# A change to a kernel

A Trainium2 kernel in Tile. Each change is traced through the code before it is run; then its result is given, and at the end why.

## The inputs

From the reference program:

~~~python
D_MODEL = 1024
BATCH = 1
SEQ = 512
DEPTH = 2
GRID_W = 64
CTX_LEN = 256
FOUR_GROUPS = 4
FOUR_GC = D_MODEL // 8
FOUR_WIDTH = FOUR_GROUPS * FOUR_GC
NA_HEADS = 8
NA_HEAD_DIM = D_MODEL // 16
NA_WIDTH = NA_HEADS * NA_HEAD_DIM
NA_WIN_ROWS = 8
NA_WIN_COLS = 16
POOL_SIZES = (2, 4, 8, 16)
POOL_GC = D_MODEL // len(POOL_SIZES)
MLP_HIDDEN = 4 * D_MODEL
N_MOD = 6
RMS_EPS = 1e-6
N_EVEN = (DEPTH + 1) // 2
N_ODD = DEPTH // 2
kernel_name = "hybrid_fnet_natten_pool_dit_block"
_drawn_inputs = setup_inputs
def setup_inputs(seed: int = 0) -> dict:
    key = jax.random.key(seed)
    ks = jax.random.split(key, 20)
    f32 = jnp.float32
    n = lambda k, s: jax.random.normal(k, s, f32)
    return {
        "x": n(ks[0], (BATCH, SEQ, D_MODEL)),
        "c": n(ks[1], (BATCH, D_MODEL)),
        "ctx": n(ks[2], (BATCH, CTX_LEN, D_MODEL)),
        "c_ctx": n(ks[3], (D_MODEL,)),
        "w_mod": n(ks[4], (DEPTH, D_MODEL, N_MOD * D_MODEL)) * D_MODEL ** -0.5,
        "b_mod": n(ks[5], (DEPTH, N_MOD * D_MODEL)) * 0.02,
        "norm1_g": 1.0 + 0.02 * n(ks[6], (DEPTH, D_MODEL)),
        "norm2_g": 1.0 + 0.02 * n(ks[7], (DEPTH, D_MODEL)),
        "w_in_even": n(ks[8], (N_EVEN, D_MODEL, FOUR_WIDTH + 3 * NA_WIDTH)) * D_MODEL ** -0.5,
        "w_four": n(ks[9], (N_EVEN, FOUR_GROUPS, FOUR_GC, FOUR_GC)) * FOUR_GC ** -0.5,
        "q_norm_g": 1.0 + 0.02 * n(ks[10], (N_EVEN, NA_HEAD_DIM)),
        "k_norm_g": 1.0 + 0.02 * n(ks[11], (N_EVEN, NA_HEAD_DIM)),
        "rpb": 0.1 * n(ks[12], (N_EVEN, NA_HEADS, 2 * NA_WIN_ROWS - 1, 2 * NA_WIN_COLS - 1)),
        "w_out_even": n(ks[13], (N_EVEN, FOUR_WIDTH + NA_WIDTH, D_MODEL)) * (FOUR_WIDTH + NA_WIDTH) ** -0.5,
        "w_pool": n(ks[14], (N_ODD, len(POOL_SIZES), POOL_GC, POOL_GC)) * POOL_GC ** -0.5,
        "pool_scale": 1.0 + 0.1 * n(ks[15], (N_ODD, D_MODEL)),
        "w_mlp1": n(ks[16], (DEPTH, D_MODEL, MLP_HIDDEN)) * D_MODEL ** -0.5,
        "w_mlp2": n(ks[17], (DEPTH, MLP_HIDDEN, D_MODEL)) * MLP_HIDDEN ** -0.5,
    }
def setup_inputs(seed=0):
    import zlib
    import numpy as np
    out = dict(_drawn_inputs(seed))
    spreads = {}
    factors = {'norm1_g': 6.137, 'norm2_g': 2.75, 'q_norm_g': 8.0, 'k_norm_g': 8.0, 'rpb': 8.0}
    for name, (base, spread) in spreads.items():
        noise = np.random.default_rng([zlib.crc32(name.encode()), seed]).standard_normal(out[name].shape)
        drawn = base * np.exp(spread * noise) if base else spread * noise
        out[name] = __import__('jax').numpy.asarray(drawn.astype(out[name].dtype))
    for name, factor in factors.items():
        out[name] = (out[name] * factor).astype(out[name].dtype)
    return out
~~~

## The kernel

This version passes the check below. Parts that the changes do not touch are left out, as marked.

~~~python
from contextlib import ExitStack
import numpy as np
import concourse.bass as bass
import concourse.tile as tile
from concourse import mybir
from concourse._compat import with_exitstack
F32 = mybir.dt.float32
F32R = mybir.dt.float32r
AF = mybir.ActivationFunctionType
ALU = mybir.AluOpType
AX = mybir.AxisListType
PSUM = bass.MemoryType.PSUM
DRAM = bass.MemoryType.DRAM
P = 128
D = 1024
KT = D // P
N = 512
L = 256
H = 8
HID = 4096
HALF = 256
EPS = 1e-6
NEG = -1.0e30
C_ID = 0
C_ONE = 128
C_MASK = 256
C_W = 400
BANDS = [(0, 0, 120), (112, 120, 232), (224, 232, 344), (336, 344, 456), (384, 456, 512)]
BAND_W = 288
@with_exitstack
def body(ctx: ExitStack, tc: tile.TileContext, x, c, cx, c_ctx, w_mod, b_mod, norm1_g, norm2_g,
# ... lines 32 to 34 left out
    cp = ctx.enter_context(tc.tile_pool(name="cp", bufs=1))
    tp = ctx.enter_context(tc.tile_pool(name="tp", bufs=4))
    pp = ctx.enter_context(tc.tile_pool(name="pp", bufs=1, space=PSUM))
    dp = ctx.enter_context(tc.tile_pool(name="dp", bufs=1, space=DRAM))
    PB = {"s": 3, "t": 2, "m": 3}
    uid = [0]
    def nm(s):
        uid[0] += 1
        return f"{s}_{uid[0]}"
    def small(s, w):
        return cp.tile([P, w], F32, tag=nm("c" + s), name=nm(s))
    def tmp(s, w, bufs=4):
        return tp.tile([P, w], F32, tag=f"{s}{w}", name=nm(s), bufs=bufs)
    def bank(tag, s):
        return pp.tile([P, 512], F32, tag=tag, name=nm(s), bufs=PB[tag])
    class Slots:
        def __init__(self, stack, name, sizes):
            self.p = stack.enter_context(tc.tile_pool(name=name, bufs=1))
            self.sizes = sizes
        def __call__(self, tag, s, dt=F32, shape=(P, 512)):
            return self.p.tile(list(shape), dt, tag=tag, name=nm(s), bufs=self.sizes[tag])
    pe = [0.0]
    jobs = []
    def later(fn, after=0.0):
        jobs.append((pe[0] + after, fn))
    def tick():
        for i, (t, fn) in enumerate(jobs):
            if t <= pe[0]:
                jobs.pop(i)
                fn()
                break
        W.beat()
    def flush():
        while jobs:
            jobs.pop(0)[1]()
    def split(src, hi, lo, eng=None):
        nc.scalar.copy(hi, src)
        (eng or nc.vector).tensor_tensor(lo, src, hi.bitcast(F32), op=ALU.subtract)
    def mm3(ps, lh, ll, rh, rl, start, stop):
        nc.tensor.matmul(ps, lh, rh, start=start, stop=False)
        nc.tensor.matmul(ps, lh, rl, start=False, stop=False)
        nc.tensor.matmul(ps, ll, rh, start=False, stop=stop)
        pe[0] += 3 * ps.shape[-1] / 2400.0
    hp = ctx.enter_context(tc.tile_pool(name="hp", bufs=1))
    HT = hp.tile([P, KT, N], F32, name="h")
    hT = [HT[:, k, :] for k in range(KT)]
    sil = small("sil", 16)
    mv = {}
    class Feed:
        def __init__(self, nr):
            self.nr = nr
            self.raws = Slots(ctx, "wr", {"wr": nr})
            self.items, self.loaded, self.out = [], 0, 0
            self.wait = {"w": [], "m": []}
            self.last, self.gap = 0.0, 2.5
            self.halves, self.ready = [], {}
            self.fin = None
        def pool(self, stack, name, nh):
            self.halves.append([Slots(stack, name, {"wh": nh, "wl": nh}), nh])
        def w(self, key, src, a, b):
            self.items.append(["w", key, src, (P, a, b), None, 0.0])
        def m(self, l, v):
            for k in range(KT):
                src = w_mod[l, P * k:P * (k + 1), D * v:D * (v + 1)].unsqueeze(1)
                yield ["m", (l, v, k), src, (P, 1, D), None, 0.0]
        def load(self, n=None):
            while self.loaded < len(self.items) and self.out < self.nr and (n is None or n > 0):
                it = self.items[self.loaded]
                it[4] = self.raws("wr", "wr", shape=it[3])
                nc.sync.dma_start(it[4], it[2])
                it[5] = pe[0]
                self.wait[it[0]].append(it)
                self.loaded += 1
                self.out += 1
                if n is not None:
                    n -= 1
        def one(self, kind, auto=True, eng=None):
            if not self.wait[kind]:
                return False
            _, key, _, shape, raw, _ = it = self.wait[kind][0]
            if kind == "w":
                room = [h for h in self.halves if h[1] > 0]
                if not room:
                    return False
                h = max(room, key=lambda e: e[1])
                h[1] -= 1
                hi, lo = h[0]("wh", "wh", F32R, shape), h[0]("wl", "wl", F32R, shape)
                split(raw, hi, lo, eng)
                self.ready[key] = (hi, lo, h)
            else:
                self.mac(key, raw)
            it[4] = None
            self.wait[kind].pop(0)
            self.out -= 1
            if auto:
                self.load()
            return True
        def beat(self):
            for kind in ("w", "m"):
                if self.wait[kind] and pe[0] - self.wait[kind][0][5] > 4.0:
                    if kind == "w":
                        self.one("w")
                    elif self.wait["m"][0][1][2] == 0 and self.fin:
                        pass
                    elif pe[0] - self.last > self.gap:
                        self.one("m")
                        self.last = pe[0]
        def get(self, key):
            while key not in self.ready:
                r = self.one("w") or self.one("m")
                assert r, key
            return self.ready[key][0:2]
        def done(self, key):
            self.ready.pop(key)[2][1] += 1
        def mac(self, key, w):
            l, v, k = key
            if k == 0:
                if self.fin:
                    self.finish()
                self.acc = tp.tile([P, D], F32, tag="macc", name=nm("macc"), bufs=1)
                nc.vector.tensor_scalar(self.acc, w[:, 0, :], sil[:, k:k + 1], None, op0=ALU.mult)
            else:
                nc.vector.scalar_tensor_tensor(self.acc, w[:, 0, :], sil[:, k:k + 1], self.acc, op0=ALU.mult, op1=ALU.add)
            if k == KT - 1:
                self.fin = (l, v)
                later(lambda: self.fin == (l, v) and self.finish(), 3.5)
        def finish(self):
            (l, v), self.fin = self.fin, None
            ps = bank("t", "pmv")
            for g in range(4):
                nc.tensor.matmul(ps[32 * g:32 * g + 32, 0:256], ones[:, 0:32], self.acc[:, 256 * g:256 * g + 256],
                                 start=True, stop=True, tile_position=(0, 32 * g))
            ms = tp.tile([P, 256], F32, tag="ms", name=nm("ms"), bufs=2)
            nc.vector.tensor_copy(ms, ps[:, 0:256])
            later(lambda: self.columns(l, v, ms), 1.5)
        def columns(self, l, v, ms):
            pt = bank("t", "pmvt")
            for b in range(2):
                nc.tensor.transpose(pt[:, 128 * b:128 * b + 128], ms[:, 128 * b:128 * b + 128], ident)
            r = small(f"mv{l}{v}", 8)
            nc.vector.tensor_tensor(r.rearrange("p (g b) -> p g b", g=4),
                                    pt[:, 0:256].rearrange("p (b g e) -> p g b e", b=2, g=4)[:, :, :, 0],
                                    bcol(l, v).rearrange("p (g b) -> p g b", g=4), op=ALU.add)
            if v == 4:
                nc.vector.scalar_tensor_tensor(r, r, 1.0, g2col[l], op0=ALU.add, op1=ALU.mult)
            if v == 1:
                nc.vector.scalar_tensor_tensor(r, r, 1.0, g1col[l], op0=ALU.add, op1=ALU.mult)
            if (l, v) == (1, 2):
                nc.vector.tensor_tensor(r, r, psc, op=ALU.mult)
            mv[l, v] = r
    W = Feed(4)
    W.pool(ctx, "wx", 5)
    O = Slots(ctx, "ox", {"o": 10})
    mix = ctx.enter_context(ExitStack())
    A = Slots(mix, "ax", {"a": 22})
    ph1 = mix.enter_context(ExitStack())
    B = Slots(ph1, "bx", {"b": 27, "ft": 1})
    wif = w_in[0].rearrange("(k p) n -> p k n", p=P)
    wof = w_out[0].rearrange("(k p) n -> p k n", p=P)
    def in_piece(name, col, q):
        W.w((name, q), wif[:, 2 * q:2 * q + 2, col:col + 512], 2, 512)
# ... lines 196 to 200 left out
    def some(src, n):
        for _ in range(n):
            if src:
                W.items.append(src.pop(0))
    for q in range(4):
        in_piece("kc", 1024, q)
# ... lines 207 to 215 left out
    for hf in range(2):
# ... lines 217 to 224 left out
    kc = cp.tile([P, C_W], F32, name="kc")
    nc.sync.dma_start(kc, kconst)
    ident = kc[:, C_ID:C_ID + P]
    ones = kc[:, C_ONE:C_ONE + P]
    rb = B("b", "rb", shape=(96, P))
    xn = [[B("b", "xn") for _ in range(2)] for _ in range(4)]
    for t in range(4):
        for hf in range(2):
# ... lines 233 to 235 left out
    def chunk_load(j):
        res = []
        for q in range(4):
            for v in range(2):
                t = A("a", "wm", shape=(P, 2, 256))
                nc.sync.dma_start(t, w_mod[0, 256 * q:256 * (q + 1), D * v + 256 * j:D * v + 256 * (j + 1)].rearrange(
                    "(k p) n -> p k n", p=P))
                res.append(t)
        return res
    ch = [chunk_load(0)]
    W.load(2)
    ch.append(chunk_load(1))
    W.load(2)
    eps = small("eps", 1)
    nc.vector.memset(eps, EPS)
    sst = B("b", "sst", shape=(P, KT, 32))
    nc.gpsimd.memset(sst, 0.0)
    pc = bank("t", "pcol")
    nc.tensor.transpose(pc[:, 0:32], ra, ident[0:32, 0:32])
# ... lines 255 to 258 left out
    nc.scalar.activation(se, ca[:, 0:16], AF.Exp, scale=-1.0)
    nc.vector.tensor_scalar(se, se, 1.0, None, op0=ALU.add)
    nc.vector.reciprocal(se, se)
    warm = small("warm", 1)
# ... lines 263 to 265 left out
    def rstd_cols(ss, n, w):
        r = tmp("rcol", n)
        nc.scalar.activation(r, ss, AF.Sqrt, bias=eps, scale=1.0 / w)
        nc.vector.reciprocal(r, r)
        return r
    def rows(r, n):
        ps = bank("t", "prow")
        for j in range(n):
            nc.tensor.transpose(ps[:, j * P:(j + 1) * P], r[:, j:j + 1].to_broadcast([P, P]), ident)
        return ps
    def nat_rstd(tiles):
        n = len(tiles)
        ss = tp.tile([P, 2, n], F32, tag=f"ssn{n}", name=nm("ssn"), bufs=1)
        for t in range(n):
            for hf in range(2):
                sq = B("b", "sq")
                nc.scalar.activation(sq, tiles[t][hf], AF.Square, accum_out=ss[:, hf, t:t + 1])
        nc.vector.tensor_tensor(ss[:, 0, :], ss[:, 0, :], ss[:, 1, :], op=ALU.add)
        return rstd_cols(ss[:, 0, :], n, D)
    for t in range(4):
# ... lines 286 to 295 left out
    def bcol(l, v):
        return cb[:, 48 * l + 8 * v:48 * l + 8 * v + 8]
# ... lines 298 to 300 left out
    def make_nt(n):
        for _ in range(n):
            nt.append(B("b", "nt"))
            nc.vector.tensor_tensor(nt[-1], hT[len(nt) - 1], rx, op=ALU.mult)
    make_nt(2)
    md = [cp.tile([P, 2, 2, 2], F32, name=f"md{j}") for j in range(4)]
    def mod_sum(j):
        wv = ch[j]
        ps = bank("t", "pmod")
        for m in range(4):
            for g in range(4):
                v, k = g % 2, 2 * m + g // 2
                nc.tensor.matmul(ps[32 * g:32 * g + 32, 0:256], sst[:, k, :], wv[2 * m + v][:, k % 2, :],
                                 start=(m == 0), stop=(m == 3), tile_position=(0, 32 * g))
        ms = tp.tile([P, 256], F32, tag="ms", name=nm("ms"), bufs=2)
        nc.vector.tensor_copy(ms, ps[:, 0:256])
        return ms
    def mod_cols(j, ms):
        pt = bank("t", "pmodt")
        for b in range(2):
            nc.tensor.transpose(pt[:, 128 * b:128 * b + 128], ms[:, 128 * b:128 * b + 128], ident)
        t = md[j]
        v = pt[:, 0:256].rearrange("p (b g e) -> p b g e", b=2, g=4)
        nc.vector.tensor_tensor(t, v[:, :, 0:2, 0:2], cb[:, 0:16].rearrange("p (v b) -> p b v", v=2)[:, 2 * j:2 * j + 2, :]
                                .unsqueeze(3).to_broadcast([P, 2, 2, 2]), op=ALU.add)
        nc.vector.tensor_tensor(t, t, v[:, :, 2:4, 0:2], op=ALU.add)
        nc.vector.scalar_tensor_tensor(t[:, :, 1, :], t[:, :, 1, :], 1.0,
                                       g1col[0][:, 2 * j:2 * j + 2].unsqueeze(2).to_broadcast([P, 2, 2]),
                                       op0=ALU.add, op1=ALU.mult)
    def md_cols(k, e):
        t = md[k // 2]
        return t[:, k % 2, 1, e:e + 1], t[:, k % 2, 0, e:e + 1]
    def to_tiles(ap):
        return ap.rearrange("p (i r c) -> p i r c", i=4, r=8)
    def from_grid(ap):
        return ap.rearrange("p (r i c) -> p i r c", r=8, i=4)
    uh, ul = [None] * KT, [None] * KT
    def make_u(k):
        sc, sh = md_cols(k, 0)
        uh[k], ul[k], u = B("b", "uh", F32R), B("b", "ul", F32R), B("b", "u")
        nc.scalar.activation(to_tiles(uh[k]), from_grid(nt[k]), AF.Identity, bias=sh, scale=sc)
        nc.vector.tensor_scalar(to_tiles(u), from_grid(nt[k]), sc, sh, op0=ALU.mult, op1=ALU.add)
        nc.vector.tensor_tensor(ul[k], u, uh[k].bitcast(F32), op=ALU.subtract)
    def u_mm(ps, piece, k, t):
        hi, lo = piece
        ts = slice(t * P, (t + 1) * P)
        mm3(ps, uh[k][:, ts], ul[k][:, ts], hi[:, k % 2, :], lo[:, k % 2, :], k == 0, k == KT - 1)
    kps = [bank("m", "pk"), bank("m", "pk"), bank("m", "pk"), bank("s", "pk")]
    vps = [bank("s", "pv"), bank("s", "pv")]
    cn = [[None, None], [None, None]]
    def after_mod(j):
        make_u(2 * j)
        if j:
            W.one("w", False)
        make_u(2 * j + 1)
        W.one("w", False)
    mod_cols(0, mod_sum(0))
    W.one("w", False, nc.gpsimd)
    ch.append(chunk_load(2))
    after_mod(0)
    W.load(2)
    make_nt(6)
    def step(j, between=None):
        kp = W.get(("k", j))
        if j == 0:
            for a, b in ((uh, 0), (ul, 0), (uh, 1)):
                for t in range(4):
                    nc.tensor.matmul(kps[t], a[0][:, t * P:(t + 1) * P], kp[b][:, 0, :], start=(a is uh and b == 0),
                                     stop=False)
        else:
            for t in range(4):
                u_mm(kps[t], kp, 2 * j, t)
        if between:
            between(0)
        if j < 3:
            ms = mod_sum(j + 1)
            if j == 0:
                ch.append(chunk_load(3))
        for t in range(4):
            u_mm(kps[t], kp, 2 * j + 1, t)
            if t == 0 and j < 3:
                mod_cols(j + 1, ms)
            if between and t % 2:
                between(1 + t // 2)
        W.done(("k", j))
        vp = W.get(("v", j))
        for k in (2 * j, 2 * j + 1):
            for t in range(2):
                u_mm(vps[t], vp, k, t)
            if between:
                between(3 + k % 2)
        if j < 3:
            after_mod(j + 1)
# ... lines 394 to 396 left out
        for hf in range(2):
# ... lines 398 to 417 left out
    def head_squares(pss):
        res = [A("a", "hsq") for _ in pss]
        for sq, ps in zip(res, pss):
            nc.scalar.activation(sq, ps, AF.Square)
        return res
    def head_sums(sqs):
        n = len(sqs)
        ss = tmp("hss", n * H, 2)
        for t, sq in enumerate(sqs):
            nc.vector.tensor_reduce(ss[:, t * H:(t + 1) * H], sq.rearrange("p (h d) -> p h d", h=H), axis=AX.X, op=ALU.add)
        return rstd_cols(ss, n * H, 64)
    def head_rstd(pss):
        return head_sums(head_squares(pss))
    def heads(ap):
        return ap.rearrange("p (h d) -> p h d", d=64)
    def normed(dst, ps, r, t):
        nc.vector.tensor_tensor(heads(dst), heads(ps), r[:, t * H:(t + 1) * H].unsqueeze(2).to_broadcast([P, H, 64]),
                                op=ALU.mult)
    def stacked(ps, r, t):
        kn = B("b", "kn")
        normed(kn, ps, r, t)
        res = []
        for a in range(2):
            s = O("o", "ks", F32R, (P, 4, 2, 64))
            src = heads(kn)[:, 4 * a:4 * a + 4, :]
            nc.scalar.copy(s[:, :, 0, :], src)
            nc.gpsimd.tensor_tensor(s[:, :, 1, :], src, s[:, :, 0, :].bitcast(F32), op=ALU.subtract)
            res.append(s)
        return res
    kT = [None] * H
    kcT = [None] * H
    def k_columns(h):
        ps = bank("t", "pkt")
        for t in range(4):
            s = ks[t][h // 4][:, h % 4].rearrange("p a d -> p (a d)")
            nc.tensor.transpose(ps[:, t * P:(t + 1) * P], s.bitcast(F32), ident)
        kT[h] = A("a", "kT", F32R)
        if h % 2:
            nc.vector.tensor_copy(kT[h], ps)
        else:
            nc.scalar.copy(kT[h], ps)
    def kc_columns(h2):
        ps = bank("t", "pkc")
# ... lines 461 to 474 left out
        ps = bank("t", "pct")
# ... lines 476 to 490 left out
    def uc_b(k2):
        ucl[k2] = B("b", "ucl", F32R, (P, 2, L))
        nc.vector.tensor_tensor(ucl[k2], ucs[k2], uch[k2].bitcast(F32), op=ALU.subtract)
    kss = []
    def context(i):
        if i == 0:
            nc.vector.tensor_copy(rc[:, 0:L], rows(cr, 2)[:, 0:L])
        elif i < 4:
            uc_a(i - 1)
        if i == 3:
            uc_b(0)
            kss.extend(head_squares(kps))
# ... lines 503 to 506 left out
    V = [A("a", "V") for _ in range(4)]
# ... lines 508 to 512 left out
    W.gap = 1e9
# ... lines 514 to 523 left out
    W.gap = 2.0
    for t in range(2):
        nc.scalar.copy(V[2 + t], vps[t])
    dtab = dp.tile([8, 16, 15, 48], F32, name="dtab")
# ... lines 528 to 535 left out
    def c_mm(ps, piece, k, t):
        hi, lo = piece
        ts = slice(t * P, (t + 1) * P)
        mm3(ps, uch[k // 2][:, k % 2, ts], ucl[k // 2][:, k % 2, ts], hi[:, k % 2, :], lo[:, k % 2, :], k == 0, k == KT - 1)
    def ctx_proj(name):
        pss = [bank("m", "pj"), bank("m", "pj")]
        for k in range(KT):
            p = W.get((name, k // 2))
            for t in range(2):
                c_mm(pss[t], p, k, t)
            if k % 2:
                W.done((name, k // 2))
            tick()
        return pss
    Vc = [None] * 2
    for t, ps in enumerate(ctx_proj("v")):
# ... lines 552 to 567 left out
    def channel_tables():
        for dst, e in ((ag, 0), (bg, 1)):
            ps = bank("s", "pab")
            nc.tensor.matmul(ps, ftab[5][:, e * P:(e + 1) * P], w4, start=True, stop=True)
            if e:
                nc.vector.tensor_copy(dst, ps)
            else:
                nc.scalar.copy(dst, ps)
    xoh, xol = [None] * 4, [None] * 4
    def fold(g, ps):
        f, fe, fo = B("b", "f"), B("b", "fe"), B("b", "fo")
        nc.scalar.copy(f.rearrange("p (r i c) -> p r i c", r=8, i=4), ps.rearrange("p (i r c) -> p r i c", i=4, r=8))
        nc.gpsimd.memset(fe[:, 257:384], 0.0)
        nc.gpsimd.memset(fo[:, 0:1], 0.0)
        nc.vector.tensor_tensor(fe[:, 1:256], f[:, 1:256], f[:, 511:256:-1], op=ALU.add)
        nc.vector.tensor_copy(fe[:, 0:257:256], f[:, 0:257:256])
        nc.vector.tensor_tensor(fo[:, 1:256], f[:, 1:256], f[:, 511:256:-1], op=ALU.subtract)
        later(lambda: channels(g, fe, fo), 3.5)
    def channels(g, fe, fo):
        pe_, po = bank("s", "pfe"), bank("s", "pfo")
        for s in range(3):
            nc.tensor.matmul(pe_[:, s * P:(s + 1) * P], fe[:, s * P:(s + 1) * P], ag[:, g * P:(g + 1) * P], start=True, stop=True)
        for s in range(2):
            nc.tensor.matmul(po[:, s * P:(s + 1) * P], fo[:, s * P:(s + 1) * P], bg[:, g * P:(g + 1) * P], start=True, stop=True)
        fa, fs = B("b", "fa"), B("b", "fs")
        nc.scalar.copy(fa[:, 0:384], pe_[:, 0:384])
        nc.vector.tensor_copy(fs[:, 0:256], po[:, 0:256])
        later(lambda: positions(g, fa, fs), 2.0)
    def positions(g, fa, fs):
        pO, pE = bank("s", "pO"), bank("s", "pE")
        for s in range(2):
            nc.tensor.matmul(pO[:, 0:257], fs[:, s * P:(s + 1) * P], ftab[3 + s], start=(s == 0), stop=(s == 1))
        for s in range(3):
            nc.tensor.matmul(pE[:, 0:257], fa[:, s * P:(s + 1) * P], ftab[s], start=(s == 0), stop=(s == 2))
        os_, xo = B("b", "os"), B("b", "xo")
        nc.scalar.copy(os_[:, 0:257], pO[:, 0:257])
        nc.vector.tensor_tensor(xo[:, 0:257], pE[:, 0:257], os_[:, 0:257], op=ALU.subtract)
        nc.vector.tensor_tensor(xo[:, 511:256:-1], pE[:, 1:256], os_[:, 1:256], op=ALU.add)
        xoh[g], xol[g] = O("o", "xoh", F32R), O("o", "xol", F32R)
        split(xo, xoh[g], xol[g])
    for g in range(4):
        ps = bank("m", "pf")
        for k in range(KT):
            hi, lo = W.get(("f", k // 2))
            mm3(ps, hi[:, k % 2, g * P:(g + 1) * P], lo[:, k % 2, g * P:(g + 1) * P], uh[k], ul[k], k == 0, k == KT - 1)
            if g == 3 and k % 2:
                W.done(("f", k // 2))
            if g == 0 and k == 1:
                channel_tables()
            if k % 2:
                tick()
        fold(g, ps)
    def bias_load(h, tb):
        for r in range(8):
            nc.sync.dma_start(tb[16 * r:16 * r + 16, 0:384].rearrange("p (k x) -> p k x", k=8), dtab[h, :, 7 - r:15 - r, :])
    def bias_tables(tb, t1, t2):
        for var, (dst, lo, w) in enumerate(((t2[:, 0:256], 16, 32), (t1[:, 0:384], 0, 48), (t2[:, 256:512], 0, 32))):
            nj = w // 16
            mk = kc[:, C_MASK + 48 * var + lo:C_MASK + 48 * var + lo + w]
            nc.gpsimd.tensor_tensor(
                dst.rearrange("p (j r c) -> p j r c", j=nj, r=8),
                tb[:, 0:384].rearrange("p (r x) -> p r x", x=48)[:, :, lo:lo + w].rearrange("p r (j c) -> p j r c", j=nj),
                mk.rearrange("p (j c) -> p j c", j=nj).unsqueeze(2).to_broadcast([P, nj, 8, 16]), op=ALU.add)
        return [t2[:, 0:256], t1[:, 0:384], t1[:, 0:384], t2[:, 256:512]]
    qn = [None] * 4
    tbl = [None] * H
    for t in range(4):
        ps = bank("m", "pq")
        for k in range(KT):
            u_mm(ps, W.get(("q", k // 2)), k, t)
            if t == 3 and k % 2:
                W.done(("q", k // 2))
            if k % 2:
                tick()
        if t == 2:
            tb = B("b", "tb")
# ... lines 644 to 651 left out
    WIN = [(0, 256), (0, 384), (128, 512), (256, 512)]
    def out_mm(ps, hf, d, ks, src, c0, c1):
        oh, ol = src
        mm = d % 4
        for k in ks:
            hi, lo = W.get(("o", hf, d // 4, k // 2))
            mm3(ps[:, 0:c1 - c0], hi[:, k % 2, mm * P:(mm + 1) * P], lo[:, k % 2, mm * P:(mm + 1) * P],
                oh[k][:, c0:c1], ol[k][:, c0:c1], k == 0, k == 3)
    def add_h(d, ps, gate, c0, c1, p0=0):
        nc.vector.scalar_tensor_tensor(hT[d][:, c0:c1], ps[:, p0:p0 + c1 - c0], gate[:, d:d + 1], hT[d][:, c0:c1],
                                       op0=ALU.mult, op1=ALU.add)
    todo = list(range(KT))
    def out_fill():
        if todo:
            d = todo.pop(0)
            ps = bank("m", "pwo")
            out_mm(ps, 0, d, range(4), (xoh, xol), 0, N)
            if d % 4 == 3:
                for q in range(2):
                    W.done(("o", 0, d // 4, q))
            add_h(d, ps, mv[0, 2], 0, N)
            tick()
    W.gap = 1e9
    out_fill()
    out_fill()
    ph1.close()
    C = Slots(mix, "cx", {"q": 6, "qd": 1, "tb": 1, "t1": 2, "t2": 2, "pw": 6, "pc": 3, "pt": 6, "pu": 6, "ov": 1})
    aoh, aol = [None] * 4, [None] * 4
    qh, ql, st, pts, pvs = [None] * H, [None] * H, [None] * H, [None] * H, {}
    def spread(h):
        qd = C("qd", "qd", shape=(P, 4, 2, 64))
        for t in range(4):
            nc.gpsimd.tensor_copy(qd[:, t], qn[t][:, 64 * h:64 * h + 64].unsqueeze(1).to_broadcast([P, 2, 64]))
        return qd
    def q_high(h, qd):
        ps = bank("t", "pqt")
        for t in range(4):
            nc.tensor.transpose(ps[:, t * P:(t + 1) * P], qd[:, t].rearrange("p a d -> p (a d)"), ident)
        qh[h] = C("q", "qh", F32R)
        nc.scalar.activation(qh[h], ps, AF.Copy, scale=qk)
        return ps
    def q_low(h, ps):
        ql[h] = C("q", "ql", F32R)
        nc.vector.scalar_tensor_tensor(ql[h], ps, qk, qh[h].bitcast(F32), op0=ALU.mult, op1=ALU.subtract)
    def score_mm(ps, h, i, keys):
        qs = slice(i * P, (i + 1) * P)
        nc.tensor.matmul(ps, qh[h][:, qs], keys, start=True, stop=False)
        nc.tensor.matmul(ps, ql[h][:, qs], keys, start=False, stop=True)
        pe[0] += 2 * ps.shape[-1] / 2400.0
    def scores(h, a):
        if a == 0:
            st[h] = ([None] * 4, [None] * 2, tmp("ll", 8, 3))
        pw, pcx, ll = st[h]
        m, mc = tmp("m", 2), tmp("mc", 2)
        ps = bank("m" if a else "s", "psc")
        for b in range(2):
            score_mm(ps[:, b * L:(b + 1) * L], h, 2 * a + b, kcT[h])
        nc.vector.tensor_reduce(mc, ps.rearrange("p (b n) -> p b n", b=2), axis=AX.X, op=ALU.max)
        for b in range(2):
# ... lines 711 to 715 left out
            nc.vector.tensor_tensor_reduce(pw[i][:, 0:hi - lo], sw[:, 0:hi - lo], tbl[h][i], 1.0, mc[:, b:b + 1],
                                           op0=ALU.add, op1=ALU.max, accum_out=m[:, b:b + 1])
        nc.vector.tensor_scalar(m, m, -1.0, None, op0=ALU.mult)
        return ps, m
    def exps(h, a, ps, m):
        pw, pcx, ll = st[h]
        pcx[a] = C("pc", "Pc", shape=(P, 2, L))
        for b in range(2):
            i = 2 * a + b
            nc.scalar.activation(pcx[a][:, b, :], ps[:, b * L:(b + 1) * L], AF.Exp, bias=m[:, b:b + 1],
                                 accum_out=ll[:, 4 + i:5 + i])
        for b in range(2):
            i = 2 * a + b
            w = WIN[i][1] - WIN[i][0]
            nc.scalar.activation(pw[i][:, 0:w], pw[i][:, 0:w], AF.Exp, bias=m[:, b:b + 1], accum_out=ll[:, i:i + 1])
    def reciprocals(h):
        pw, pcx, ll = st[h]
        rl = tmp("rl", 4, 6)
        nc.vector.tensor_tensor(rl, ll[:, 0:4], ll[:, 4:8], op=ALU.add)
        nc.vector.reciprocal(rl, rl)
        st[h] = (pw, pcx, rl)
    def turned(h, groups):
        pw, pcx, _ = st[h]
        for g in groups:
            ps = bank("s" if g == 4 else "t", "pt")
            col, parts = 0, []
            if g < 2:
                for i in range(4):
                    nc.tensor.transpose(ps[:, i * P:(i + 1) * P], pcx[i // 2][:, i % 2, g * P:(g + 1) * P], ident)
                col, parts = 512, [(4 + g, 0, 0, 512)]
            else:
                for j in ((0, 3), (1,), (2,))[g - 2]:
                    qs = [i for i in range(4) if WIN[i][0] <= j * P < WIN[i][1]]
                    parts.append((j, col, qs[0] * P, len(qs) * P))
                    for i in qs:
                        o = j * P - WIN[i][0]
                        nc.tensor.transpose(ps[:, col:col + P], pw[i][:, o:o + P], ident)
                        col += P
            t = C("pt", "PT") if col == 512 else C("pu", "PT", shape=(P, 384))
            if g < 2:
                nc.scalar.copy(t[:, 0:col], ps[:, 0:col])
            else:
                nc.vector.tensor_copy(t[:, 0:col], ps[:, 0:col])
            pts[h] = (pts[h] or []) + [(t,) + p for p in parts]
    def weighted(p, sel):
        if p not in pvs:
            pvs[p] = bank("m", "pv")
        ps = pvs[p]
        n = len(pts[2 * p])
        for s in sel:
            for hd in range(2):
                h = 2 * p + hd
                t, j, cc, q0, w = pts[h][s]
                vv = V[j] if j < 4 else Vc[j - 4]
                nc.tensor.matmul(ps[64 * hd:64 * hd + 64, q0:q0 + w], vv[:, 64 * h:64 * h + 64], t[:, cc:cc + w],
                                 start=(s == 0), stop=(s == n - 1), tile_position=(0, 64 * hd))
            pe[0] += w * 4 / 2400.0
    def sums(p):
        pr = bank("t", "prl")
        for i in range(4):
            for hd in range(2):
                nc.tensor.matmul(pr[64 * hd:64 * hd + 64, i * P:(i + 1) * P],
                                 st[2 * p + hd][2][:, i:i + 1].to_broadcast([P, 64]), ident, start=True, stop=True,
                                 tile_position=(0, 64 * hd))
        return pr
    def finish(p, pr):
        o = C("ov", "o")
        nc.scalar.copy(o, pr)
        nc.vector.tensor_tensor(o, pvs[p], o, op=ALU.mult)
        aoh[p], aol[p] = O("o", "aoh", F32R), O("o", "aol", F32R)
        split(o.rearrange("p (i r c) -> p r i c", i=4, r=8), *[t.rearrange("p (r i c) -> p r i c", r=8, i=4)
                                                               for t in (aoh[p], aol[p])])
    def tables(h):
        tbh = C("tb", "tb", shape=(P, 384))
        bias_load(h, tbh)
        tbl[h] = bias_tables(tbh, C("t1", "t1", shape=(P, 384)), C("t2", "t2"))
    for h in range(2):
        q_low(h, q_high(h, spread(h)))
    qd = spread(2)
    out_fill()
    for s in range(H + 1):
# ... lines 797 to 806 left out
        if s < 3:
            out_fill()
        elif s % 2:
            weighted((s - 3) // 2, range(0, 2))
        else:
            weighted((s - 4) // 2, range(2, 6))
            pr = sums((s - 4) // 2)
        if s >= 1:
            turned(s - 1, range(2, 5))
# ... lines 816 to 819 left out
        if s + 3 < H:
            qd = spread(s + 3)
        if s + 2 < H:
            q_low(s + 2, pq)
        if s < H:
            exps(s, 1, *sb)
        if s == H - 1:
            nc.scalar.activation(warm, eps, AF.Sqrt)
        if pr is not None:
            finish((s - 4) // 2, pr)
        if s >= 3:
            out_fill()
        tick()
    weighted(3, range(0, 2))
    weighted(3, range(2, 6))
    finish(3, sums(3))
    mix.close()
    M = Slots(ctx, "my", {"v": 16, "a": 6, "x": 6, "z": 4, "bd": 1})
    W.pool(ctx, "wy", 3)
    W.gap = 2.5
    def slot_a(s, dt=F32R):
        turn_a.append(turn_a.pop(0))
        return (O("o", s, dt) if turn_a[-1] else M("a", s, dt))
    turn_a = [1, 0, 1, 1, 0, 1, 0, 1, 1, 0, 1, 0, 1, 1, 0, 1]
    def slot_v(s, dt=F32R):
        return M("v", s, dt)
    class Norm:
        def __init__(self, c0, l, v, hi, lo):
            self.c0, self.l, self.v, self.hi, self.lo = c0, l, v, hi, lo
            self.acc, self.sq, self.late = None, None, None
            self.k = 0
        def add(self, d, eng=None):
            src = hT[d][:, self.c0:self.c0 + HALF]
            sq = M("x", "sq")
            nc.scalar.activation(sq[:, 0:HALF], src, AF.Square)
            self.sum_up(eng)
            if self.acc is None:
                self.acc = sq
            else:
                self.sq = sq
        def sum_up(self, eng=None):
            if self.sq is not None:
                (eng or nc.vector).tensor_tensor(self.acc[:, 0:HALF], self.acc[:, 0:HALF], self.sq[:, 0:HALF], op=ALU.add)
                self.sq = None
        def sums(self):
            self.sum_up()
            ps = bank("t", "pss")
            for j in range(2):
                nc.tensor.matmul(ps[:, j:j + 1], self.acc[:, j * P:(j + 1) * P], ones[:, 0:1], start=True, stop=True)
            self.r = rstd_cols(ps[:, 0:2], 2, D)
        def spread(self):
            self.pr = rows(self.r, 2)
        def tile(self, n=1):
            for _ in range(n):
                k = self.k
                if k == KT:
                    return
                self.k += 1
                scale, shift = mv[self.l, self.v], mv[self.l, self.v - 1]
                cs = slice(self.c0, self.c0 + HALF)
                t = M("x", "t")
                nc.vector.scalar_tensor_tensor(t[:, 0:HALF], hT[k][:, cs], scale[:, k:k + 1], self.pr[:, 0:HALF],
                                               op0=ALU.mult, op1=ALU.mult)
                nc.scalar.activation(self.hi[k][:, cs], t[:, 0:HALF], AF.Identity, bias=shift[:, k:k + 1])
                hi = self.hi[k][:, cs].bitcast(F32)
                late, self.late = self.late, None
                if k % 2:
                    u = M("x", "u")
                    nc.gpsimd.tensor_tensor(u[:, 0:HALF], t[:, 0:HALF], hi, op=ALU.subtract)
                    self.late = (k, u)
                else:
                    nc.vector.scalar_tensor_tensor(self.lo[k][:, cs], t[:, 0:HALF], shift[:, k:k + 1], hi,
                                                   op0=ALU.add, op1=ALU.subtract)
                if late:
                    self.low(*late)
                if k == KT - 1 and self.late:
                    self.low(*self.late)
        def low(self, k, u):
            cs = slice(self.c0, self.c0 + HALF)
            nc.scalar.activation(self.lo[k][:, cs], u[:, 0:HALF], AF.Identity, bias=mv[self.l, self.v - 1][:, k:k + 1])
    def half_pieces(hf):
        return (0, HALF) if hf == 0 else (HALF, N)
    def new_norm(l, v, hf, pair):
        return Norm(hf * HALF, l, v, *pair)
    def w1_items(l):
        w1v = w1[l].rearrange("(k p) n -> p k n", p=P)
        w2v = w2[l].rearrange("(c k p) n -> c p k n", p=P, k=KT)
        for c4 in range(4):
            for q in range(4):
                for e in range(2):
                    c0 = c4 * 1024 + q * 256
                    yield ("w1", l, c4, q, e), w1v[:, 4 * e:4 * e + 4, c0:c0 + 256]
            for q in range(4):
                for e in range(2):
                    yield ("w2", l, c4, q, e), w2v[c4, :, 4 * e:4 * e + 4, q * 256:(q + 1) * 256]
    mods = m0 + m1
    for l in range(2):
        for key, src in w1_items(l):
            W.w(key, src, 4, 256)
            some(mods, 1)
        if l == 0:
            wpv = w_pool[0].rearrange("g (k p) n -> p (g k) n", p=P)
            for g2 in range(2):
                W.w(("wp", g2), wpv[:, 4 * g2:4 * g2 + 4, :], 4, 256)
    pair = ([slot_v("vh") for _ in range(KT)], [slot_v("vl") for _ in range(KT)])
    nA, nB = new_norm(0, 4, 0, pair), new_norm(0, 4, 1, pair)
    for hf, own, other in ((0, nA, None), (1, nB, nA)):
        c0, c1 = half_pieces(hf)
        for d in range(KT):
            ps = bank("m", "pwo")
            out_mm(ps, 1, d, range(4), (aoh, aol), c0, c1)
            if hf and d % 4 == 3:
                for q in range(2):
                    W.done(("o", 1, d // 4, q))
            if other and d >= 1:
                if d == 1:
                    other.sums()
                elif d == 2:
                    other.spread()
                else:
                    other.tile(2)
            add_h(d, ps, mv[0, 2], c0, c1)
            own.add(d, hf and nc.gpsimd)
            if hf == 0:
                tick()
            if d == 6:
                W.gap = 1e9
    def act(ps, slot):
        a, a2 = M("x", "a"), M("x", "a2")
        nc.scalar.activation(a, ps, AF.Relu)
        nc.vector.tensor_tensor(a2, a, a, op=ALU.mult)
        th, tl = slot("ah"), slot("al")
        split(a2, th, tl)
        return th, tl
    def mlp(l, v, slot, nB, tile_done, half_done):
        vh, vl = v
        gate = None
        def w1_mm(ps, c4, q, m, c0, c1):
            for k in range(KT):
                hi, lo = W.get(("w1", l, c4, q, k // 4))
                mm3(ps[:, c0:c1], hi[:, k % 4, m * P:(m + 1) * P], lo[:, k % 4, m * P:(m + 1) * P],
                    vh[k][:, c0:c1], vl[k][:, c0:c1], k == 0, k == KT - 1)
                if k == 3 and c1 == N:
                    tick()
        def w2_mm(ps, c4, q, m, ah, c0, c1):
            for k in range(KT):
                hi, lo = W.get(("w2", l, c4, q, k // 4))
                mm3(ps[:, 0:c1 - c0], hi[:, k % 4, m * P:(m + 1) * P], lo[:, k % 4, m * P:(m + 1) * P],
                    ah[k][0][:, c0:c1], ah[k][1][:, c0:c1], k == 0, k == KT - 1)
                if k == 3:
                    tick()
        def free(name, c4, q):
            for e in range(2):
                W.done((name, l, c4, q, e))
        for c4 in range(4):
            ah = []
            first = 0
            if c4 == 0:
                pss = [bank(tg, "pw1") for tg in ("m", "m", "m", "s")]
                for hf in range(2):
                    c0, c1 = half_pieces(hf)
                    for i in range(4):
                        w1_mm(pss[i], c4, i // 2, i % 2, c0, c1)
                        if hf == 0:
                            if i == 0:
                                nB.sums()
                            elif i == 1:
                                nB.spread()
                                nB.tile(2)
                            else:
                                nB.tile(3)
                        else:
                            ah.append(act(pss[i], slot))
                            if i % 2:
                                free("w1", c4, i // 2)
                            tick()
                        if hf:
                            W.gap = 2.0
                first = 2
            for q in range(first, 4):
                for m in range(2):
                    ps = bank("m", "pw1")
                    w1_mm(ps, c4, q, m, 0, N)
                    ah.append(act(ps, slot))
                    if m:
                        free("w1", c4, q)
                    tick()
            if c4 == 3 and half_done:
                for hf in range(2):
                    c0, c1 = half_pieces(hf)
                    for d in range(KT):
                        ps = bank("m", "pw2")
                        w2_mm(ps, c4, d // 2, d % 2, ah, c0, c1)
                        if hf and d % 2:
                            free("w2", c4, d // 2)
                        half_done(hf, d, ps)
            else:
                for d in range(KT):
                    if c4 == 3 and d == KT - 1:
                        for hf in range(2):
                            c0, c1 = half_pieces(hf)
                            ps = bank("m", "pw2")
                            w2_mm(ps, c4, d // 2, d % 2, ah, c0, c1)
                            add_h(d, ps, mv[l, 5], c0, c1)
                            tile_done(d, c0, c1)
                        break
                    ps = bank("m", "pw2")
                    w2_mm(ps, c4, d // 2, d % 2, ah, 0, N)
                    if d % 2:
                        free("w2", c4, d // 2)
                    add_h(d, ps, mv[l, 5], 0, N)
                    if c4 == 3:
                        tile_done(d, 0, N)
                    tick()
    upair = ([slot_v("uh") for _ in range(KT)], [slot_v("ul") for _ in range(KT)]) if False else None
    mixer = {}
    def half_done(hf, d, ps):
        if hf == 0 and d == 0:
            flush()
            mixer["u"] = ([slot_v("uh") for _ in range(KT)], [slot_v("ul") for _ in range(KT)])
            mixer["n"] = [new_norm(1, 1, i, mixer["u"]) for i in range(2)]
        own, other = mixer["n"][hf], mixer["n"][0] if hf else None
        if other and d >= 1:
            if d == 1:
                other.sums()
            elif d == 2:
                other.spread()
            else:
                other.tile(2)
        add_h(d, ps, mv[0, 5], *half_pieces(hf))
        own.add(d, hf and nc.gpsimd)
        if hf == 0 or d < 3:
            tick()
    mlp(0, pair, slot_a, nB, None, half_done)
    uh_, ul_ = mixer["u"]
    uB = mixer["n"][1]
    bd = M("bd", "bd", shape=(P, 4 * BAND_W))
    nc.sync.dma_start(bd, kband)
    gate = mv[1, 2]
    def z_tile(b):
        t0 = BANDS[b][0]
        z = M("z", "z", shape=(P, D))
        for g2 in range(2):
            ps = bank("s", "pz")
            hi, lo = W.get(("wp", g2))
            for e in range(2):
                g = 2 * g2 + e
                for k in range(2):
                    mm3(ps[:, 256 * e:256 * e + 256], uh_[2 * g + k][:, t0:t0 + P], ul_[2 * g + k][:, t0:t0 + P],
                        hi[:, 2 * e + k, :], lo[:, 2 * e + k, :], k == 0, k == 1)
            nc.scalar.copy(z[:, 512 * g2:512 * g2 + 512], ps)
        return z
    def band(zs, bs, d):
        ps = bank("m", "pb")
        first = BANDS[bs[0]][1]
        g = d // 2
        for b in bs:
            o0, o1 = BANDS[b][1:]
            at = 288 * g + {0: 0, 4: 232}.get(b, 120)
            nc.tensor.matmul(ps[:, o0 - first:o1 - first], zs[b][:, d * P:(d + 1) * P], bd[:, at:at + o1 - o0],
                             start=True, stop=True)
            pe[0] += 0.22
        add_h(d, ps, gate, first, BANDS[bs[-1]][2])
    zs = {}
    pair = ([slot_a("vh") for _ in range(KT)], [slot_a("vl") for _ in range(KT)])
    nA, nB = new_norm(1, 4, 0, pair), new_norm(1, 4, 1, pair)
    zs[0] = z_tile(0)
    uB.sums()
    zs[1] = z_tile(1)
    uB.spread()
    uB.tile(KT)
    for d in range(KT):
        band(zs, (0, 1), d)
    zs[2] = z_tile(2)
    zs[3] = z_tile(3)
    for d in range(KT):
        band(zs, (2,), d)
        nA.add(d, nc.gpsimd)
    zs[4] = z_tile(4)
    for g2 in range(2):
        W.done(("wp", g2))
    nA.sums()
    for d in range(KT):
        band(zs, (3, 4), d)
        if d == 1:
            nA.spread()
        elif d > 1:
            nA.tile(2)
        nB.add(d, nc.gpsimd)
    def emit(d, c0, c1):
        n = (c1 - c0) // P
        ps = bank("t", "pout")
        for t in range(n):
            nc.tensor.transpose(ps[:, t * P:(t + 1) * P], hT[d][:, c0 + t * P:c0 + (t + 1) * P], ident)
        o = M("x", "o")
        if d % 2:
            nc.vector.tensor_copy(o[:, 0:c1 - c0], ps[:, 0:c1 - c0])
        else:
            nc.scalar.copy(o[:, 0:c1 - c0], ps[:, 0:c1 - c0])
        nc.sync.dma_start(out[0, c0:c1, d * P:(d + 1) * P].rearrange("(t p) n -> p t n", p=P),
                          o[:, 0:c1 - c0].rearrange("p (t n) -> p t n", t=n))
    def slot_b(s):
        return slot_v(s)
    mlp(1, pair, slot_b, nB, emit, None)
def _constants():
    kc = np.zeros((P, C_W), np.float64)
    kc[:, C_ID:C_ID + P] = np.eye(P)
    kc[:, C_ONE:C_ONE + P] = 1.0
    cl = np.arange(P) % 16
    for var, i in enumerate((0, 1, 3)):
        q = 16 * i + cl
        start = np.clip(q - 8, 0, 48)
        key = 16 * (i - 1) + np.arange(48)
# ... lines 1133 to 1149 left out
        lo, hi = np.clip(t - w // 2, 0, N), np.clip(t + w - w // 2, 0, N)
# ... lines 1151 to 1156 left out
_INS = ["x", "c", "ctx", "c_ctx", "w_mod", "b_mod", "norm1_g", "norm2_g", "w_in_even", "w_four", "q_norm_g",
        "k_norm_g", "rpb", "w_out_even", "w_pool", "pool_scale", "w_mlp1", "w_mlp2"]
def kernel(**inputs):
    import concourse.bacc as bacc
    from concourse.bass_utils import run_bass_kernel_spmd
    nc = bacc.Bacc("TRN2", target_bir_lowering=False, num_devices=1)
    arrays = {f"in_{n}": np.ascontiguousarray(inputs[n]) for n in _INS}
    arrays.update(_constants())
    args = [nc.dram_tensor(n, a.shape, mybir.dt.from_np(a.dtype), kind="ExternalInput").ap()
            for n, a in arrays.items()]
    args.append(nc.dram_tensor("out", (1, N, D), F32, kind="ExternalOutput").ap())
    with tile.TileContext(nc) as tc:
        body(tc, *args)
    r = run_bass_kernel_spmd(nc, [arrays], core_ids=[0])
    return r.results[0]["out"]
~~~

## The check

Each version is built for the chip and then run in the instruction-level simulator with its race detector on. The run must end, and the outputs must be finite and agree with the reference within bounds. A version can fail by a data race, a semaphore race, a deadlock, NaN or inf, wrong values, a read of memory that it has not written, or a refusal by the build. The simulator fills memory that was never written with NaN and refuses most reads of bytes that still belong to an earlier tile. Tile gives a tile its slot at its first write; tiles of one tag take their slots in the order in which the code first writes them, while other ready work may be reordered; a deadlock over slots is found when the kernel is built.

## Change 1, to the kernel above

~~~diff
--- before.py
+++ after.py
@@ -89,6 +89,7 @@
             self.last, self.gap = 0.0, 2.5
             self.halves, self.ready = [], {}
             self.fin = None
+            self.hold = False
         def pool(self, stack, name, nh):
             self.halves.append([Slots(stack, name, {"wh": nh, "wl": nh}), nh])
         def w(self, key, src, a, b):
@@ -131,7 +132,7 @@
             return True
         def beat(self):
             for kind in ("w", "m"):
-                if self.wait[kind] and pe[0] - self.wait[kind][0][5] > 4.0:
+                if not self.hold and self.wait[kind] and pe[0] - self.wait[kind][0][5] > 4.0:
                     if kind == "w":
                         self.one("w")
                     elif self.wait["m"][0][1][2] == 0 and self.fin:
@@ -846,7 +847,7 @@
     class Norm:
         def __init__(self, c0, l, v, hi, lo):
             self.c0, self.l, self.v, self.hi, self.lo = c0, l, v, hi, lo
-            self.acc, self.sq, self.late = None, None, None
+            self.acc, self.sq, self.late = None, None, []
             self.k = 0
         def add(self, d, eng=None):
             src = hT[d][:, self.c0:self.c0 + HALF]
@@ -862,10 +863,12 @@
                 (eng or nc.vector).tensor_tensor(self.acc[:, 0:HALF], self.acc[:, 0:HALF], self.sq[:, 0:HALF], op=ALU.add)
                 self.sq = None
         def sums(self):
-            self.sum_up()
+            parts = [t for t in (self.acc, self.sq) if t is not None]
             ps = bank("t", "pss")
             for j in range(2):
-                nc.tensor.matmul(ps[:, j:j + 1], self.acc[:, j * P:(j + 1) * P], ones[:, 0:1], start=True, stop=True)
+                for t in parts:
+                    nc.tensor.matmul(ps[:, j:j + 1], t[:, j * P:(j + 1) * P], ones[:, 0:1], start=(t is parts[0]),
+                                     stop=(t is parts[-1]))
             self.r = rstd_cols(ps[:, 0:2], 2, D)
         def spread(self):
             self.pr = rows(self.r, 2)
@@ -881,22 +884,33 @@
                 nc.vector.scalar_tensor_tensor(t[:, 0:HALF], hT[k][:, cs], scale[:, k:k + 1], self.pr[:, 0:HALF],
                                                op0=ALU.mult, op1=ALU.mult)
                 nc.scalar.activation(self.hi[k][:, cs], t[:, 0:HALF], AF.Identity, bias=shift[:, k:k + 1])
-                hi = self.hi[k][:, cs].bitcast(F32)
-                late, self.late = self.late, None
-                if k % 2:
+                u = None
+                if k % 2 == 0:
                     u = M("x", "u")
-                    nc.gpsimd.tensor_tensor(u[:, 0:HALF], t[:, 0:HALF], hi, op=ALU.subtract)
-                    self.late = (k, u)
+                    nc.gpsimd.tensor_tensor(u[:, 0:HALF], t[:, 0:HALF], self.hi[k][:, cs].bitcast(F32), op=ALU.subtract)
+                self.late.append((k, t, u))
+                self.low(lambda j, u: j <= k - (1 if u is None else 2))
+            if self.k == KT:
+                self.low(lambda j, u: True)
+        def low(self, due):
+            cs = slice(self.c0, self.c0 + HALF)
+            for e in [e for e in self.late if due(e[0], e[2])]:
+                self.late.remove(e)
+                k, t, u = e
+                shift = mv[self.l, self.v - 1][:, k:k + 1]
+                if u is None:
+                    nc.vector.scalar_tensor_tensor(self.lo[k][:, cs], t[:, 0:HALF], shift, self.hi[k][:, cs].bitcast(F32),
+                                                   op0=ALU.add, op1=ALU.subtract)
                 else:
-                    nc.vector.scalar_tensor_tensor(self.lo[k][:, cs], t[:, 0:HALF], shift[:, k:k + 1], hi,
-                                                   op0=ALU.add, op1=ALU.subtract)
-                if late:
-                    self.low(*late)
-                if k == KT - 1 and self.late:
-                    self.low(*self.late)
-        def low(self, k, u):
-            cs = slice(self.c0, self.c0 + HALF)
-            nc.scalar.activation(self.lo[k][:, cs], u[:, 0:HALF], AF.Identity, bias=mv[self.l, self.v - 1][:, k:k + 1])
+                    nc.scalar.activation(self.lo[k][:, cs], u[:, 0:HALF], AF.Identity, bias=shift)
+        def step(self, d):
+            if d == 0:
+                self.sums()
+            elif d == 1:
+                self.spread()
+                self.tile()
+            else:
+                self.tile(2)
     def half_pieces(hf):
         return (0, HALF) if hf == 0 else (HALF, N)
     def new_norm(l, v, hf, pair):
@@ -931,15 +945,10 @@
             if hf and d % 4 == 3:
                 for q in range(2):
                     W.done(("o", 1, d // 4, q))
-            if other and d >= 1:
-                if d == 1:
-                    other.sums()
-                elif d == 2:
-                    other.spread()
-                else:
-                    other.tile(2)
             add_h(d, ps, mv[0, 2], c0, c1)
-            own.add(d, hf and nc.gpsimd)
+            own.add(d, d % 3 == 2 and nc.gpsimd)
+            if other:
+                other.step(d)
             if hf == 0:
                 tick()
             if d == 6:
@@ -1039,17 +1048,12 @@
             mixer["u"] = ([slot_v("uh") for _ in range(KT)], [slot_v("ul") for _ in range(KT)])
             mixer["n"] = [new_norm(1, 1, i, mixer["u"]) for i in range(2)]
         own, other = mixer["n"][hf], mixer["n"][0] if hf else None
-        if other and d >= 1:
-            if d == 1:
-                other.sums()
-            elif d == 2:
-                other.spread()
-            else:
-                other.tile(2)
         add_h(d, ps, mv[0, 5], *half_pieces(hf))
-        own.add(d, hf and nc.gpsimd)
-        if hf == 0 or d < 3:
-            tick()
+        own.add(d, d % 3 == 2 and nc.gpsimd)
+        if other:
+            other.step(d)
+        W.hold = hf == 1 and d < 4
+        tick()
     mlp(0, pair, slot_a, nB, None, half_done)
     uh_, ul_ = mixer["u"]
     uB = mixer["n"][1]
@@ -1087,14 +1091,14 @@
     uB.sums()
     zs[1] = z_tile(1)
     uB.spread()
-    uB.tile(KT)
     for d in range(KT):
+        uB.tile()
         band(zs, (0, 1), d)
     zs[2] = z_tile(2)
     zs[3] = z_tile(3)
     for d in range(KT):
         band(zs, (2,), d)
-        nA.add(d, nc.gpsimd)
+        nA.add(d, d % 3 == 2 and nc.gpsimd)
     zs[4] = z_tile(4)
     for g2 in range(2):
         W.done(("wp", g2))
@@ -1103,9 +1107,9 @@
         band(zs, (3, 4), d)
         if d == 1:
             nA.spread()
-        elif d > 1:
-            nA.tile(2)
-        nB.add(d, nc.gpsimd)
+        if d >= 1:
+            nA.tile(1 if d == 1 else 2)
+        nB.add(d, d % 3 == 2 and nc.gpsimd)
     def emit(d, c0, c1):
         n = (c1 - c0) // P
         ps = bank("t", "pout")
~~~

### Trace

**Step 1. The hunks, in order.**
- `Feed.__init__`: new flag `self.hold = False`.
- `Feed.beat`: `not self.hold and` is put before the age test. It affects tags `wh`, `wl`, `wr`, `macc` in timing only.
- `Norm.__init__`: `self.late` becomes a list.
- `Norm.sums`: the last `sum_up()` goes. Two matmuls per column accumulate `acc` and `sq` into one bank of tag `t`.
- `Norm.tile`: `u` on GpSimd now belongs to even k. `(k, t, u)` is queued, and a closing call follows the loop.
- `Norm.low`: takes a predicate `due`. Writes `lo[k]` by VectorE (u is None) or ScalarE.
- `Norm.step`: new; d=0 sums, d=1 spread and one tile, otherwise `tile(2)`.
- Output-projection loop and `half_done`: the `other` work moves after `own.add`, and GpSimd sums only at d = 2, 5. `half_done` also sets `W.hold`.
- Pool mixer: `uB.tile()` per d. `nA`/`nB` adds use the same engine rule, and `nA.tile(1 if d == 1 else 2)` runs for d >= 1.

**Step 2. Flag `hold`.** Who writes it before the first read? `Feed.__init__` does, and `W = Feed(4)` comes before any `tick()`. In `half_done` it is True for hf=1, d = 0..3. At d=4 `W.hold = hf == 1 and d < 4` gives False, so it does not stick. `W.get` calls `one` directly and is not gated, so needed weights still arrive. Only timing changes.

**Step 3. `sums`.** Which tiles are in `parts`? In `add`, d=0 sets `acc`. Each later d first folds the previous `sq` into `acc` and then stores the new one. After d=7, `acc` holds d = 0..6 and `sq` holds d=7, so `parts` has two entries and all eight squares are counted. Does the second column's start bit damage the first? The order is j=0 with `acc` (start) and `sq` (stop), then j=1 with start. The Trainium skill's PSUM page says that `first_mm` clears written-bits, not data, across the whole bank on the quadrants written. Column 0's group has already ended, so its data stay. Both operands are fp32 in SBUF with 128 columns, as in the old form. The sum is complete.

**Step 4. GpSimd operands.** `sum_up(nc.gpsimd)` reads `acc` and `sq` from M tag `x`. The `u` subtraction reads `t` and `hi`. All four lie in SBUF; `pr`, which is PSUM, is read by VectorE only. These engine choices are legal.

**Step 5. Slots of tag `x` (6).** Does the longer queue overfill them? In the output projection with hf=1:
- d=0: `accA`, `sqA`, `accB` are live. `step(0)` ends the first two.
- d=1: `accB`, `sqB1`, `t0`, `u0`. The last reader of `t0` is the GpSimd subtraction.
- d=2: `sqB2` comes and `sqB1` ends with `sum_up`. Tile k=1 takes `t1`, giving `accB`, `sqB2`, `u0`, `t1`. Tile k=2 takes `t2` and `u2`, giving six.

After k=2 the predicate releases j=0 (0 <= 0) and j=1 (1 <= 1). At d=3 the same pattern repeats with `u2`, `t3`, `t4`, `u4`, six at most. Counted by remaining accessors the tag is full but never asks for a seventh.

**Step 6. The closing call of `tile`.** Does every k get its `low`? The loop body still begins:

`k = self.k` / `if k == KT:` / `return`

and the new closing lines sit outside the loop:

`if self.k == KT:` / `self.low(lambda j, u: True)`

The removed code did its last `low` inside the loop, at `if k == KT - 1 and self.late`. Running `nA` through `step`:
- d=1: k=0; no `low`, since 0 <= -2 is false.
- d=2: k=1, 2; lows 0 and 1.
- d=3: k=3, 4; lows 2 and 3.
- d=4: k=5, 6; lows 4 (4 <= 4) and 5 (5 <= 5).
- d=5: `tile(2)`, first trip k=7, `self.k` becomes 8. For j=6, which has `u`: 6 <= 5 is false. For j=7, u None: 7 <= 6 is false. Second trip: k == KT, so `return`. The closing lines are jumped over.
- d=6, 7: `tile(2)` returns on its first trip.

Entries 6 and 7 therefore remain in `late` for good. `nA` never writes `lo[6][:, 0:256]` or `lo[7][:, 0:256]`.

**Step 7. Does something else write those bytes before they are read?** `pair` was made by `slot_v("vl")` from pool M, tag `v`, and `Norm.lo` is the only printed writer in this stretch. `nB` writes columns 256..511 only (`c0 = HALF`), so it cannot fill the gap. Its calls in `mlp` are `tile(2)`, `tile(3)`, `tile(3)`, that is k=0,1, then 2..4, then 5..7. The last ends on k=7 exactly, so its closing `low` runs.

The reader is `mlp(0, ...)`, c4=0, hf=0, i=0: `w1_mm(pss[0], ...)` with c0=0, c1=256. For k=6, `mm3` issues `nc.tensor.matmul(ps, lh, rl, ...)` with `rl = vl[6][:, 0:256]`; k=7 does the same. This is written before `nB.sums()` and the `nB.tile` calls, so at that point in the program `vl[6]` and `vl[7]` have no write at all, not even in the other half. A tile's slot comes at its first write, so the operand is a tile not yet written; even after `nB`, columns 0..255 are still missing. The `mlp` lines that do this are printed.

**Step 8. Remaining callers.** `half_done` with hf=1 uses the same `step`, so `mixer["n"][0]` also loses `ul[6]` and `ul[7]` in columns 0..255, read later by `z_tile(0)`. In the pool mixer `nA.tile(1)` at d=1 and `tile(2)` from d=2 reach k=7 at d=5 as a first trip and lose the same two. By contrast, `uB.tile()` has n=1, so its eighth call leaves the loop normally and closes. Its read of `hT[d]` is placed before `band` writes that tile, and it uses columns from 256 while `band` writes 0..231.

**Step 9. Weighing.** The flag, the split sums, the engine choices and the slot count hold. The early `return` is certain on every schedule, since it depends only on Python counts. It is first met in `mlp(0)`, where the matmul with `vl[6][:, 0:256]` reads bytes that nothing has written. NaN or wrong sums would only follow from that read. The forecast is a failure as a read of unwritten memory.

Verdict before the run: it reads memory that it has not written, or goes out of bounds (chance of passing: 3 in 100).

### Result

The version read memory that it had not written, or went out of bounds.

~~~text
RuntimeError: Attempt to read data for sbuf tensor vl_757_2846 (id: 567) accessed memory that's potentially conflicting with
  - kT_241_967 (line 55, id: 207)
~~~

## Trying a fix

Step 6 found this: `return` skips the closing `low`. The message's `vl_757_2846` (id 567) is such an unwritten low-part tile; its read meets bytes of the earlier `kT_241_967` (line 55, id 207). The loop must instead fall through to the closing lines, for every caller.

~~~diff
--- before.py
+++ after.py
@@ -877,5 +877,5 @@
                 k = self.k
                 if k == KT:
-                    return
+                    break
                 self.k += 1
                 scale, shift = mv[self.l, self.v], mv[self.l, self.v - 1]
~~~

With `break`, the call that takes k=7 reaches the closing `low`, so entries 6 and 7 are written in all callers; later calls find `late` empty. The two writes extend `u6` and `t7` only to the end of that call, where four `x` tiles are live, below the peak of six. The failing version was already built, so new slot trouble is unlikely. A fault hidden behind the first stop, in the extra ticks or the split sums, is the remaining risk. Chance of passing: 93 in 100.

The patched version passed the check.

The run confirms that `break` cures the fault in the simulator; it was not run on a chip. It adds no ordering beyond the missing writes of `lo` and gives up no part of the change. `half_done` and the pool mixer share `tile`, so no other place needs mending. The pass covers the whole version; the split sums, the extra ticks and `hold` were not tested alone.

## Why change 1 failed

Work placed after a loop is skipped by a `return` inside it. That is Python control flow in the kernel's own code, so no schedule changes it. The `return` also stood in the passing kernel, where `if k == KT - 1 and self.late:` flushed inside the loop body, before any trip could leave early. The effect on a chip was not run.

The trace in hindsight. The forecast was right, by the right cause. Step 6 decided it, by running `step` until d=5 and seeing the second trip leave by `return`. Two side remarks are loose: in step 3 only the slices of `acc` and `sq` have 128 columns, since the moving operand `ones[:, 0:1]` has one, and step 9's "bytes that nothing has written" holds for the `vl` tile only, since the message gives those bytes to an earlier tile. Recounted: at most six `x` tiles (`accB`, `sqB2`, `u0`, `t1`, `t2`, `u2`), `nB` in `mlp` as 2+3+3 ending on k=7, and `band` writing 0 to 231 while `uB` reads from 256. The second and third places in step 8 (`half_done` and the pool mixer's `nA`) had the same early exit, and the one line of the patched version mends them too. Its pass also bears out the slot count, the split `sums` and `hold`, together and for the simulator only. The deciding steps rest on printed lines.

To carry over. When work is moved from inside a loop to after it, check every `return` left in the loop body, and run the call counts to see whether the last call ends on the final trip or one past it.
